# A change to a kernel

A Trainium2 kernel in Tile. Each change is traced through the code before it is run; then its result is given, and at the end why.

## The inputs

From the reference program:

~~~python
D_MODEL = 1024
BATCH = 1
SEQ = 1024
DEPTH = 1
DEC_BATCH = 1
DEC_SEQ = 512
PAST_LEN = 128
HEAD_DIM = 64
DIL_PAIRS = ((128, 1), (512, 4), (2048, 16))
HEADS_PER_DIL = 4
N_ATTN_HEADS = HEADS_PER_DIL * len(DIL_PAIRS)
ATTN_WIDTH = N_ATTN_HEADS * HEAD_DIM
N_GMLP_GROUPS = 4
GMLP_GROUP_DIM = 64
GMLP_WIDTH = N_GMLP_GROUPS * GMLP_GROUP_DIM
GMLP_CHUNK = 128
MIX_WIDTH = ATTN_WIDTH + GMLP_WIDTH
IN_WIDTH = 3 * ATTN_WIDTH + 2 * GMLP_WIDTH
D_FF = ((-(-8 * D_MODEL // 3) + 255) // 256) * 256
N_MOD = 6
RMS_EPS = 1e-6
LN_EPS = 1e-5
NEG_INF = -1e30
kernel_name = "hybrid_dilated_attn_gmlp_encoder"
_drawn_inputs = setup_inputs
def setup_inputs(seed: int = 0) -> dict:
    key = jax.random.key(seed)
    ks = jax.random.split(key, 18)
    f32 = jnp.float32
    nrm = lambda k, shape, s: jax.random.normal(k, shape, f32) * s
    gain = lambda k, shape: 1.0 + 0.02 * jax.random.normal(k, shape, f32)
    return {
        "x_prompt": jax.random.normal(ks[0], (BATCH, SEQ, D_MODEL), f32),
        "x_sample": jax.random.normal(ks[1], (DEC_BATCH, DEC_SEQ, D_MODEL), f32),
        "c_prompt": jax.random.normal(ks[2], (BATCH, D_MODEL), f32),
        "c_sample": jax.random.normal(ks[3], (DEC_BATCH, D_MODEL), f32),
        "w_ada": nrm(ks[4], (DEPTH, D_MODEL, N_MOD * D_MODEL), 0.5 * D_MODEL ** -0.5),
        "b_ada": nrm(ks[5], (DEPTH, N_MOD * D_MODEL), 0.02),
        "g_pre_mix": gain(ks[6], (DEPTH, D_MODEL)),
        "w_in": nrm(ks[7], (DEPTH, D_MODEL, IN_WIDTH), D_MODEL ** -0.5),
        "w_s": nrm(ks[8], (DEPTH, N_GMLP_GROUPS, GMLP_CHUNK, GMLP_CHUNK), GMLP_CHUNK ** -0.5),
        "b_s": gain(ks[9], (DEPTH, N_GMLP_GROUPS, GMLP_CHUNK)),
        "g_gmlp": gain(ks[10], (DEPTH, GMLP_WIDTH)),
        "w_out": nrm(ks[11], (DEPTH, MIX_WIDTH, D_MODEL), MIX_WIDTH ** -0.5),
        "g_post_mix": gain(ks[12], (DEPTH, D_MODEL)),
        "g_pre_ffn": gain(ks[13], (DEPTH, D_MODEL)),
        "w_gu": nrm(ks[14], (DEPTH, D_MODEL, 2 * D_FF), D_MODEL ** -0.5),
        "w_down": nrm(ks[15], (DEPTH, D_FF, D_MODEL), D_FF ** -0.5),
        "g_post_ffn": gain(ks[16], (DEPTH, D_MODEL)),
    }
def setup_inputs(seed=0):
    import zlib
    import numpy as np
    out = dict(_drawn_inputs(seed))
    spreads = {}
    factors = {'g_pre_mix': 6.865,
     'b_s': 30.847,
     'g_gmlp': 28.344,
     'g_post_mix': 8.0,
     'g_pre_ffn': 19.714,
     'g_post_ffn': 33.803}
    for name, (base, spread) in spreads.items():
        noise = np.random.default_rng([zlib.crc32(name.encode()), seed]).standard_normal(out[name].shape)
        drawn = base * np.exp(spread * noise) if base else spread * noise
        out[name] = __import__('jax').numpy.asarray(drawn.astype(out[name].dtype))
    for name, factor in factors.items():
        out[name] = (out[name] * factor).astype(out[name].dtype)
    return out
~~~

## The kernel

This version passes the check below. Parts that the changes do not touch are left out, as marked.

~~~python
import math
from contextlib import ExitStack
import numpy as np
import concourse.bass as bass
import concourse.tile as tile
from concourse import bass_isa, mybir
F32 = mybir.dt.float32
F32R = mybir.dt.float32r
I32 = mybir.dt.int32
AF = mybir.ActivationFunctionType
ALU = mybir.AluOpType
AX = mybir.AxisListType
PSUM = bass.MemoryType.PSUM
DRAM = bass.MemoryType.DRAM
RED = bass_isa.ReduceOp
D = 1024
KC = 8
NG = 3
TG = 512
DFF = 2816
NJ = DFF // 128
RMS_EPS = 1e-6
LN_EPS = 1e-5
NEG = -1e30
GELU_C = math.sqrt(2.0 / math.pi)
GELU_A = 0.044715
RSQRT_MAGIC = 0x5F3759DF
def alibi(h):
    return float(np.float32(2.0) ** (np.float32(-8.0) * np.float32(h + 1) / np.float32(12)))
def distance_tables():
    k = np.arange(128)[:, None]
    out = []
    w = np.arange(256)[None, :]
    d = np.abs(w - 64 - k)
    out.append(np.where(d <= 64, -d, NEG))
    for b in (-1, 0, 1):
        n = np.arange(128)[None, :]
        d = np.abs(2 * (n - k) + b)
        out.append(np.where(d <= 64, -4 * d, NEG))
    n = np.arange(128)[None, :]
    d = np.abs(n - k)
    out.append(np.where((n - k) % 2 == 0, -8 * d, NEG))
    out.append(np.where((n - k) % 4 == 0, -4 * d, NEG))
    return np.concatenate([np.asarray(o, np.float32) for o in out], axis=1)
def v3(ap, w):
    return ap.rearrange("p (a b) -> p a b", b=w)
def weave(a, b):
    todo = [a, b]
    while todo:
        g = todo.pop(0)
        try:
            next(g)
        except StopIteration:
            continue
        todo.append(g)
        yield
class Group:
    def __init__(self, halves, st, c):
        self.halves = halves
        self.n = TG * len(halves)
        self.st = st
        self.nt = self.n // 128
        self.c = c
class Layer:
    def __init__(self, tc, ctx, a):
        self.tc = tc
        self.nc = tc.nc
        self.a = a
        self.P = Group([0, 1], 8, 0)
        self.S = Group([2], 4, 1)
        pool = lambda name, **kw: ctx.enter_context(tc.tile_pool(name=name, bufs=1, **kw))
        self.cp = pool("cp")
        self.sb = pool("sb")
        self.ps = pool("ps", space=PSUM)
        self.dr = pool("dr", space=DRAM)
        self.mix = self.dr.tile([NG, KC, 128, TG], F32, name="mix")
        self.x1 = self.dr.tile([NG, 128, KC, TG], F32, name="x1")
        self.h = {}
        self.rs2 = {}
        self.pending = []
        self.wlo = 0
        self.ready = {}
        self.ada_due = -RATE[3]
        self.back = []
        self.ada = iter(())
    BUFS = dict(wraw=4, whl=4, h=16, sc=5, qk=4, v=5, st=3, vm=2, pp=2, ta=3, tb=2, tj=1, xc=2, acc=2, rs=2, rq=4, gs=2)
    def t(self, tag, shape, dt=F32):
        return self.sb.tile(shape, dt, tag=tag, name=tag, bufs=self.BUFS[tag])
    def t4(self, tag, dt=F32):
        return self.t(tag, [128, 1024], dt)
    def t2(self, tag, dt=F32):
        return self.t(tag, [128, 512], dt)
    PBUFS = dict(mm=4, st=2, pv=2)
    def p(self, tag):
        return self.ps.tile([128, 512], F32, tag="p" + tag, name="p" + tag, bufs=self.PBUFS[tag])
    def tick(self, n):
        if n < 0:
            self.flush()
        while n and self.back:
            if next(self.back[0], self) is self:
                self.back.pop(0)
            else:
                n -= 1
    def flush(self):
        todo, self.pending = self.pending, []
        with self.tc.high_priority(offset=EARLY["s"]):
            for f in todo:
                f()
    def split(self, hi, lo, src, eng=None):
        self.nc.scalar.copy(hi, src)
        (eng or self.nc.vector).tensor_tensor(out=lo, in0=src, in1=hi.bitcast(F32), op=ALU.subtract)
    def weights(self, src, n=1024, share=0):
        ws = []
        for o in range(0, n, 512):
            e = min(512, n - o)
            w = self.t("whl", [128, 2, 512], F32R)
            raw = self.t2("wraw")
            self.nc.sync.dma_start(out=raw[:, :e], in_=src[:, o:o + e])
            self.wlo = (self.wlo + share) % 4
            eng = self.nc.gpsimd if self.wlo < share else self.nc.vector
            self.split(w[:, 0, :e], w[:, 1, :e], raw[:, :e], eng)
            ws.append(w)
        return ws
    def mm(self, out, lhsT, rhs, start, stop=True):
        self.nc.tensor.matmul(out, lhsT, rhs, start=start, stop=stop, skip_group_check=True)
    def mm3(self, out, w, kcs, hs, first=True, last=True):
        n = len(kcs)
        for i, (k, hk) in enumerate(zip(kcs, hs)):
            o = slice(128 * (k % 4), 128 * (k % 4) + 128)
            wh, wl = w[k // 4][:, 0, o], w[k // 4][:, 1, o]
            self.mm(out, wh, hk[:, 0], first and i == 0, False)
            self.mm(out, wh, hk[:, 1], False, False)
            self.mm(out, wl, hk[:, 0], False, last and i == n - 1)
    def rsqrt(self, y, v, t, ss, scale, eps):
        nc = self.nc
        nc.vector.tensor_scalar(out=v, in0=ss, scalar1=scale, scalar2=eps, op0=ALU.mult, op1=ALU.add)
        nc.vector.tensor_scalar(out=y.bitcast(I32), in0=v.bitcast(I32), scalar1=1, scalar2=None,
                                op0=ALU.arith_shift_right)
        nc.vector.tensor_scalar(out=y.bitcast(I32), in0=y.bitcast(I32), scalar1=-1, scalar2=RSQRT_MAGIC,
                                op0=ALU.mult, op1=ALU.add)
        for _ in range(3):
            nc.vector.tensor_tensor(out=t, in0=y, in1=y, op=ALU.mult)
            nc.vector.scalar_tensor_tensor(out=t, in0=v, scalar=-0.5, in1=t, op0=ALU.mult, op1=ALU.mult)
            nc.vector.scalar_tensor_tensor(out=y, in0=t, scalar=1.5, in1=y, op0=ALU.add, op1=ALU.mult)
    def square_sum(self, squares):
        nc = self.nc
        acc = self.t2("acc")
        for i, sq in enumerate(squares):
            if i == 0:
                sq(acc)
            else:
                t = self.t2("ta")
                sq(t)
                nc.vector.tensor_tensor(out=acc, in0=acc, in1=t, op=ALU.add)
        return acc
    def rms_slow(self, ss):
        self.nc.gpsimd.partition_all_reduce(ss, ss, channels=128, reduce_op=RED.add)
        y = self.t("rs", [128, 512])
        self.rsqrt(y, self.t2("tb"), self.t2("tb"), ss, 1.0 / D, RMS_EPS)
        return y
    def rms(self, ss, keep=True):
        with self.tc.high_priority(offset=EARLY["r"]):
            return self.rms_now(ss, keep)
    def rms_now(self, ss, keep):
        nc = self.nc
        n = ss.shape[-1] // 128
        ps = self.p("st")
        for i in range(n):
            self.mm(ps[:, 2 * i:2 * i + 2], ss[:, 128 * i:128 * i + 128], self.ones.broadcast_to((128, 2)), i == 0)
        y = self.t("rq", [128, 4])[:, :n]
        nc.vector.tensor_scalar(out=y, in0=ps[:, 0:2 * n:2], scalar1=1.0 / D, scalar2=RMS_EPS, op0=ALU.mult, op1=ALU.add)
        nc.gpsimd.tensor_tensor(out=y, in0=y, in1=self.half8[:, :n], op=ALU.pow)
        return self.spread(y, keep) if keep is not None else y
    def spread(self, y, keep):
        nc = self.nc
        n = y.shape[-1]
        dg = self.t2("tb")
        ps = self.p("st")
        for i in range(n):
            o = slice(128 * i, 128 * i + 128)
            nc.scalar.activation(dg[:, o], self.ident, AF.Copy, scale=y[:, i:i + 1])
            self.mm(ps[:, o], self.ones.broadcast_to((128, 128)), dg[:, o], i == 0)
        if not keep:
            return ps
        rs = self.t("rs", [128, 512])
        nc.scalar.copy(rs, ps)
        return rs
    def load_chunk(self, src, tag="xc"):
        x = self.t2(tag)
        self.nc.sync.dma_start(out=x, in_=src)
        return x
    def constants(self):
        nc, a, cp = self.nc, self.a, self.cp
        self.par = cp.tile([128, 96], F32, name="par")
        nc.sync.dma_start(out=self.par, in_=a["par"])
        self.cst = cp.tile([128, 128 + 896], F32, name="cst")
        nc.scalar.dma_start(out=self.cst[:, 0:128], in_=a["cst"][:, 0:128])
        c = self.cst
        self.ident = c[:, 0:128]
        o = 128
        self.D0, self.D1, self.D2 = c[:, o:o + 256], c[:, o + 256:o + 640], c[:, o + 640:o + 768]
        self.D2s = c[:, o + 768:o + 896]
        p = self.par
        self.gains = [p[:, 8 * i:8 * i + 8] for i in range(4)]
        self.b_ada = p[:, 32:80].rearrange("p (m k) -> p m k", k=8)
        cT = v3(p[:, 80:96], 2)
        self.mod = cp.tile([128, 6, 8, 2], F32, name="mod")
        self.G = [cp.tile([128, 8, 2], F32, name=f"G{i}") for i in range(4)]
        self.part = cp.tile([128, 8, 2], F32, name="part")
        self.sbc = cp.tile([128, 2, 512], F32, name="sbc")
        self.ones = cp.tile([128, 1], F32, name="ones")
        nc.gpsimd.memset(self.ones, 1.0)
        self.half8 = cp.tile([128, 8], F32, name="half8")
        nc.gpsimd.memset(self.half8, -0.5)
        self.sil = cp.tile([128, 8, 2], F32, name="sil")
        th = cp.tile([128, 8, 2], F32, name="th")
        nc.scalar.activation(th, cT, AF.Tanh, scale=0.5)
        nc.vector.scalar_tensor_tensor(out=th, in0=th, scalar=1.0, in1=cT, op0=ALU.add, op1=ALU.mult)
        nc.vector.tensor_scalar(out=self.sil, in0=th, scalar1=0.5, scalar2=None, op0=ALU.mult)
    def gmlp_constants(self):
        wraw = self.t2("xc")
        self.nc.sync.dma_start(out=wraw, in_=self.a["ws"])
        self.wsp = self.t("v", [128, 4, 2, 128], F32R)
        self.split(self.wsp[:, :, 0], self.wsp[:, :, 1], v3(wraw, 128))
        self.row = self.t("vm", [128, 264])
        self.nc.sync.dma_start(out=self.row, in_=self.a["row"])
    def finish_mod(self, m, ks):
        nc = self.nc
        for g in range(2):
            nc.vector.tensor_tensor(out=self.mod[:, m, ks, g], in0=self.mod[:, m, ks, g],
                                    in1=self.b_ada[:, m, ks], op=ALU.add)
            i, gain, one = {1: (0, 0, 1.0), 2: (1, 1, 0.0), 4: (2, 2, 1.0), 5: (3, 3, 0.0)}.get(m, (None,) * 3)
            if i is not None:
                nc.vector.scalar_tensor_tensor(out=self.G[i][:, ks, g], in0=self.mod[:, m, ks, g], scalar=one,
                                               in1=self.gains[gain][:, ks], op0=ALU.add, op1=ALU.mult)
    def ada_first(self):
        nc = self.nc
        z = []
        for i in range(2):
            t = self.t("v", [128, 4, 256])
            nc.vector.memset(t, 0.0)
            nc.vector.tensor_copy(t[:, :, 96:98], self.sil[:, 4 * i:4 * i + 4])
            z.append(t)
        for ch in range(4):
            ps = self.p("st")
            for pc in range(4):
                w = self.t("h", [128, 2, 4, 128])
                nc.sync.dma_start(out=w, in_=self.a["wada1"][ch, pc])
                for k2 in range(2):
                    kc = 2 * pc + k2
                    for q in range(4):
                        self.mm(ps[:, 0:128], z[kc // 4][:, kc % 4, 96 - 32 * q:224 - 32 * q], w[:, k2, q],
                                kc == 0 and q == 0, kc == 7 and q == 3)
            tr = self.t2("pp")
            nc.vector.transpose(out=tr[:, 0:128], in_=ps[:, 0:128])
            ks = slice(2 * ch, 2 * ch + 2)
            nc.vector.tensor_copy(self.mod[:, 0:2, ks, :],
                                  tr[:, 0:128].rearrange("p (m k i) -> p m k i", m=2, k=2)[:, :, :, 0:2])
            self.finish_mod(0, ks)
            self.finish_mod(1, ks)
            yield
    def ada_rest(self, ms):
        nc = self.nc
        for hf in range(2):
            for g in range(2):
                t = self.t2("tj")
                s = self.sbc[:, g]
                nc.sync.dma_start(out=s, in_=self.a["crow"][:, g, 512 * hf:512 * hf + 512])
                nc.scalar.activation(t, s, AF.Tanh, scale=0.5)
                nc.vector.scalar_tensor_tensor(out=s, in0=t, scalar=1.0, in1=s, op0=ALU.add, op1=ALU.mult)
                nc.vector.tensor_scalar(out=s, in0=s, scalar1=0.5, scalar2=None, op0=ALU.mult)
            for m in ms:
                for kc in range(8):
                    w = self.t2("wraw")
                    nc.sync.dma_start(out=w, in_=self.a["wada2"][m - 2, kc, :, 512 * hf:512 * hf + 512])
                    for g in range(2):
                        o = self.part[:, kc, g:g + 1] if hf else self.mod[:, m, kc, g:g + 1]
                        nc.vector.scalar_tensor_tensor(out=w if g else self.t2("tj"), in0=w, scalar=1.0,
                                                       in1=self.sbc[:, g], op0=ALU.mult, op1=ALU.mult, accum_out=o)
                    yield
                if hf:
                    nc.vector.tensor_tensor(out=self.mod[:, m], in0=self.mod[:, m], in1=self.part, op=ALU.add)
                    self.finish_mod(m, slice(0, 8))
    def x_stats(self, load):
        nc = self.nc
        def sq(kc):
            def f(out):
                nc.scalar.activation(out, load(kc), AF.Square)
            return f
        return self.rms(self.square_sum([sq(kc) for kc in range(KC)]))
    def x_stats_behind(self, load, rs, gi):
        nc = self.nc
        acc = self.t2("acc")
        for kc in range(KC):
            x = load(kc)
            if kc == 0:
                nc.scalar.activation(acc, x, AF.Square)
            else:
                nc.scalar.activation(x, x, AF.Square)
                nc.vector.tensor_tensor(out=acc, in0=acc, in1=x, op=ALU.add)
            yield
        rs[gi] = self.rms(acc)
    def alongside(self, g):
        self.back.insert(0, weave(self.back.pop(0), g) if self.back else g)
    def modulate(self, load, rs, G, sh, c, hs, eng):
        nc = self.nc
        eng = [nc.gpsimd if e == 'P' else nc.vector for e in eng]
        for kc in range(KC):
            x = load(kc)
            t = self.t2("tb")
            nc.vector.tensor_tensor(out=t, in0=x, in1=rs, op=ALU.mult)
            h = self.t("h", [128, 2, 512], F32R)
            nc.scalar.activation(t, t, AF.Identity, bias=sh[:, kc, c:c + 1], scale=G[:, kc, c:c + 1])
            self.split(h[:, 0], h[:, 1], t, eng[kc % len(eng)])
            hs.append(h)
            yield
    def chunks(self, src):
        return lambda kc: self.load_chunk(src[:, kc])
    def resident(self, src, tags):
        ts = []
        for i, tag in enumerate(tags):
            t = self.t(tag, [128, 2, 512])
            self.nc.sync.dma_start(out=t, in_=src[:, 2 * i:2 * i + 2])
            ts.append(t)
        return lambda kc: ts[kc // 2][:, kc % 2]
    def make_h(self, gi, rs, load, eng):
        self.h[gi] = []
        return self.modulate(load, rs, self.G[0], self.mod[:, 0], 0 if gi < 2 else 1, self.h[gi], eng)
    def project(self, grp, tiles, steps, between=None):
        ws = [self.ready.pop(ti, None) or self.weights(self.a["win"][ti], share=SHARE[grp.c]) for ti, _, _ in tiles]
        for hf, gi in enumerate(grp.halves):
            if hf and between:
                between()
            for w, (_, evac, after) in zip(ws, tiles):
                ps = self.p("mm")
                self.mm3(ps, w, range(KC), self.h[gi])
                self.flush()
                with self.tc.high_priority(offset=EARLY["e"]):
                    evac(hf, ps)
                self.tick(steps)
                if hf == len(grp.halves) - 1:
                    self.pending.append(after)
        self.more_ada(len(tiles) * RATE[grp.c])
    def more_ada(self, n):
        self.ada_due += n
        while self.ada_due >= 1:
            self.ada_due -= 1
            next(self.ada, None)
    def qk_tile(self, grp, s, g, sc):
        nc = self.nc
        n, st = grp.n, grp.st
        qhl = []
        def evac(hf, ps):
            if not qhl:
                qhl.extend(self.t4("qk", F32R) for _ in range(3))
            Q, H, L = qhl
            def dst(t, r):
                if g == 0:
                    return t[r, 512 * hf:512 * hf + 512]
                k = 512 // st
                return t[r, :n].rearrange("p (c n) -> p c n", c=st)[:, :, k * hf:k * hf + k]
            def src(r):
                return ps[r] if g == 0 else ps[r].rearrange("p (n c) -> p c n", c=st)
# ... lines 364 to 372 left out
    def window(self, grp, T):
        lo, hi = 128 * T - 64, 128 * T + 192
        return max(lo, 0), min(hi, grp.n), lo
    def biased(self, out, table, slope, ps):
        self.nc.vector.scalar_tensor_tensor(out=out, in0=table, scalar=slope, in1=ps, op0=ALU.mult, op1=ALU.add)
    def scores(self, grp, s, g, qhl, sc):
        Q, H, L = qhl
# ... lines 380 to 382 left out
        if g == 0:
            for j in range(nt // 2):
                ps = self.p("st")
                for i in range(2):
                    T = 2 * j + i
# ... lines 388 to 393 left out
                e1 = 192 if j == nt // 2 - 1 else 256
                if e0 == 0 and e1 == 256:
                    self.biased(v3(dst, 256), self.D0[:, None, :].broadcast_to((128, 2, 256)), slope, v3(ps, 256))
                else:
                    self.biased(dst[:, e0:256], self.D0[:, e0:256], slope, ps[:, e0:256])
                    self.biased(dst[:, 256:256 + e1], self.D0[:, 0:e1], slope, ps[:, 256:256 + e1])
        elif g == 1 and grp is self.P:
            Qv = Q.rearrange("p (b r n) -> p r b n", b=2, r=4)
            for r in range(4):
# ... lines 403 to 426 left out
    def v_tile(self, grp, ti, strided, out):
        nc = self.nc
        vT = []
        def evac(hf, ps):
            if not vT:
                vT.append(self.t4("vm"))
            nc.scalar.copy(vT[0][:, 512 * hf:512 * hf + 512], ps)
        def after():
            out.extend(self.t("v", [128, 8, 128], F32R) for _ in range(2))
            for b in range(grp.nt // 4):
                ps = self.p("st")
                for i in range(4):
                    T = 4 * b + i
                    src = vT[0][:, T:grp.n:grp.st] if strided else vT[0][:, 128 * T:128 * T + 128]
                    nc.tensor.transpose(ps[:, 128 * i:128 * i + 128], src, self.ident)
                pv = v3(ps, 128)
                for j in range(2):
                    o = out[j][:, 4 * b:4 * b + 4]
                    self.split(o[:, :, 0:64], o[:, :, 64:128], pv[:, :, 64 * j:64 * j + 64])
        return ti, evac, after
    def natural(self, grp, t):
        if grp is self.P:
            return (t.rearrange("p (n b r) -> p r b n", b=2, r=4), t.rearrange("p (n c) -> p c n", c=8))
        v = t[:, :512].rearrange("p (n c) -> p c n", c=4)
        return v, v
# ... lines 452 to 480 left out
        def sub(o, m):
            nc.vector.tensor_tensor(out=o, in0=o, in1=m, op=ALU.subtract)
# ... lines 483 to 516 left out
    def softmax(self, grp, sc, out):
# ... lines 518 to 521 left out
        M = self.t4("st")
# ... lines 523 to 527 left out
        R = self.t4("st")
# ... lines 529 to 531 left out
    def invert(self, grp, R):
        nc = self.nc
        n, m = grp.n, grp.n // 2
        f = self.t2("tb")
        nc.scalar.copy(f[0:64, :m], R[0:64, :m])
        nc.scalar.copy(f[64:128, :m], R[64:128, m:n])
        nc.vector.reciprocal(out=f[:, :m], in_=f[:, :m])
        nc.scalar.copy(R[0:64, :m], f[0:64, :m])
        nc.scalar.copy(R[0:64, m:n], f[64:128, :m])
    def split_p(self, src):
        pp = self.t("pp", [128, 2, 512], F32R)
        n = src.shape[-1]
        with self.tc.high_priority(offset=EARLY["p"]):
            self.split(pp[:, 0, :n], pp[:, 1, :n], src, self.nc.gpsimd)
        return pp
    def weighted(self, pv, out, R):
        nc = self.nc
        t = self.t2("tb")
        nc.scalar.copy(t[0:64], pv[64:128])
        nc.vector.tensor_tensor(out=t[0:64], in0=pv[0:64], in1=t[0:64], op=ALU.add)
        nc.gpsimd.tensor_tensor(out=out, in0=t[0:64] if len(out.shape) == 2 else self.like(t[0:64], out),
                                in1=R, op=ALU.mult)
    def like(self, t, out):
        if len(out.shape) == 3:
            return t.rearrange("p (a b) -> p a b", a=out.shape[1])
        return t.rearrange("p (a b c) -> p a b c", a=out.shape[1], b=out.shape[2])
    def store_mix(self, grp, s, g, mt):
        nc = self.nc
        o = 64 * (s % 2)
        for hf, gi in enumerate(grp.halves):
            nc.sync.dma_start(out=self.mix[gi, 2 * g + s // 2, o:o + 64, :], in_=mt[0:64, 512 * hf:512 * hf + 512])
    def values(self, grp, s, sc, rr, vs):
        n, nt = grp.n, grp.nt
        pvs = [self.p("pv") for _ in grp.halves]
        seen = set()
        def group0(j, pp, e0):
            for i in range(2):
                T = 2 * j + i
                q0, q1, base = self.window(grp, T)
                for b in range(len(pvs)):
                    a0, a1 = max(q0, 512 * b), min(q1, 512 * b + 512)
                    if a0 >= a1:
                        continue
                    for part in range(2):
# ... lines 576 to 578 left out
                        seen.add(b)
        last = None
        for j in range(nt // 2):
            t = sc[0][j // 2]
# ... lines 583 to 592 left out
        R = rr[0]
        self.invert(grp, R)
        mt = self.t4("vm")
        for b in range(len(pvs)):
            self.weighted(pvs[b], mt[0:64, 512 * b:512 * b + 512], R[0:64, 512 * b:512 * b + 512])
            yield
        self.store_mix(grp, s, 0, mt)
        R1, R2 = self.natural(grp, R)
        for g in (1, 2):
            mt = self.t4("vm")
            m1, m2 = self.natural(grp, mt)
            if g == 1 and grp is self.P:
                for i in range(2):
                    pv = self.p("pv")
                    pps = []
                    for r in range(2):
                        pps.append(self.split_p(sc[1][i][:, 512 * r:512 * r + 512]))
                        yield
                    for r, pp in enumerate(pps):
                        for bk in range(2):
                            for part in range(2):
                                self.mm(pv[:, 256 * r:256 * r + 256], vs(1)[:, 2 * i + r + 4 * bk],
                                        pp[:, part, 256 * bk:256 * bk + 256], r == 0 and bk == 0 and part == 0)
                    yield
                    self.weighted(pv, m1[0:64, 2 * i:2 * i + 2], R1[0:64, 2 * i:2 * i + 2])
                    yield
            else:
                for b in range(grp.st // 4):
                    pv = self.p("pv")
                    pp = self.split_p(sc[g][:, 512 * b:512 * b + 512])
                    yield
                    for i in range(4):
                        for part in range(2):
                            self.mm(pv[:, 128 * i:128 * i + 128], vs(g)[:, 4 * b + i],
                                    pp[:, part, 128 * i:128 * i + 128], i == 0 and part == 0)
                    yield
                    self.weighted(pv, m2[0:64, 4 * b:4 * b + 4], R2[0:64, 4 * b:4 * b + 4])
                    yield
            self.store_mix(grp, s, g, mt)
    def attention_slot(self, grp, s, keep, steps, between=None):
        sc = {}
        tiles = []
        for g in range(3):
            if grp is self.P:
                sc[g] = [self.t4("sc") for _ in range(2)] if g < 2 else self.t4("sc")
            elif g == 0:
                sc[0] = [self.t4("sc")]
            elif g == 1:
                both = self.t4("sc")
                sc[1], sc[2] = both[:, 0:512], both[:, 512:1024]
            tiles.append(self.qk_tile(grp, s, g, sc))
        v12 = []
        def behind():
            rr = []
            yield from self.softmax(grp, sc, rr)
            while not v12:
                yield
            yield from self.values(grp, s, sc, rr, lambda g: v0[s % 2] if g == 0 else v12[g - 1])
        scored = tiles[-1][2]
        def after():
            scored()
            self.back.append(behind())
        tiles[-1] = tiles[-1][:2] + (after,)
        if s % 2 == 0:
            keep[0] = []
            tiles.append(self.v_tile(grp, 16 + s // 2, False, keep[0]))
        v0 = keep[0]
        tiles.append(self.v_tile(grp, 12 + s, True, v12))
        if grp is self.P and s == 0:
            tiles = [tiles[i] for i in FIRST]
            tiles[:2] = [tiles[:2]]
            tiles[1:] = [[t] for t in tiles[1:]]
        else:
            tiles = [[t] for t in tiles]
        if between:
            tiles[-2:] = [tiles[-2] + tiles[-1]]
        for t in tiles:
            self.project(grp, t, steps, between if t is tiles[-1] else None)
    def gelu2(self, ps, tag):
        nc = self.nc
        t = self.t2(tag)
        nc.scalar.activation(t, ps, AF.Square)
        nc.scalar.activation(t, t, AF.Copy, bias=GELU_C, scale=GELU_A * GELU_C)
        nc.vector.tensor_tensor(out=t, in0=t, in1=ps, op=ALU.mult)
        nc.scalar.activation(t, t, AF.Tanh)
        nc.vector.scalar_tensor_tensor(out=t, in0=t, scalar=1.0, in1=ps, op0=ALU.add, op1=ALU.mult)
        return t
    def gmlp(self, gi, steps):
        nc = self.nc
        self.gmlp_constants()
        wv = [self.weights(self.a["wgv"][i], share=SHARE[2]) for i in range(2)]
        ws = []
        for b in range(2):
            ps = self.p("mm")
            for i in range(2):
                T = 2 * b + i
                for kc in range(KC):
                    hk = self.h[gi][kc][:, :, 128 * T:128 * T + 128]
                    wk = wv[kc // 4][kc % 4 // 2][:, :, 256 * (kc % 2):256 * (kc % 2) + 256]
                    o = ps[:, 256 * i:256 * i + 256]
                    self.mm(o, hk[:, 0], wk[:, 0], i == 0 and kc == 0)
                    self.mm(o, hk[:, 1], wk[:, 0], False)
                    self.mm(o, hk[:, 0], wk[:, 1], False)
            self.flush()
            ws.append(self.gelu2(ps, "ta"))
            self.tick(steps)
        vhs = []
        for b in range(2):
# ... lines 701 to 703 left out
            nc.vector.tensor_reduce(out=st[:, 0], in_=w3, op=ALU.add, axis=AX.X)
            nc.vector.tensor_scalar(out=st[:, 0], in0=st[:, 0], scalar1=1.0 / 64, scalar2=None, op0=ALU.mult)
            bc = lambda t: t[:, :, None].broadcast_to((128, 8, 64))
            nc.vector.tensor_tensor(out=w3, in0=w3, in1=bc(st[:, 0]), op=ALU.subtract)
            sq = self.p("st")
# ... lines 709 to 718 left out
        for j in range(2):
            w = self.weights(self.a["win"][18 + j], share=SHARE[2])
            ps = self.p("mm")
            self.mm3(ps, w, range(KC), self.h[gi])
            us.append(self.gelu2(ps, "acc"))
        cc = self.t("st", [128, 2, 512])
        for T in range(4):
            pv = self.p("st")
            for g in range(4):
                lhsT = vhs[T // 2][:, 4 * (T % 2) + g].rearrange("p a b -> p (a b)")
                for part in range(2):
                    self.mm(pv[:, 128 * g:128 * g + 128], lhsT, self.wsp[:, g, part], g == 0 and part == 0)
            t = self.t2("ta")
            nc.scalar.copy(t[0:64], pv[64:128])
            pq = pv.rearrange("p (j g t) -> p j g t", j=2, g=2)
            tq = t.rearrange("p (j g t) -> p j g t", j=2, g=2)
            for g2 in range(2):
                nc.vector.tensor_tensor(out=cc[64 * g2:64 * g2 + 64, :, 128 * T:128 * T + 128],
                                        in0=pq[0:64, :, g2], in1=tq[0:64, :, g2], op=ALU.add)
        for j in range(2):
            nc.vector.scalar_tensor_tensor(
                out=v3(cc[:, j], 128), in0=v3(cc[:, j], 128), scalar=self.row[:, 256 + j:257 + j],
                in1=self.row[:, None, 128 * j:128 * j + 128].broadcast_to((128, 4, 128)),
                op0=ALU.mult, op1=ALU.add)
            nc.vector.scalar_tensor_tensor(out=us[j], in0=cc[:, j], scalar=0.5, in1=us[j], op0=ALU.mult, op1=ALU.mult)
            nc.sync.dma_start(out=self.mix[gi, 6 + j], in_=us[j])
        self.tick(2 * steps)
    def post(self, gi, product, G, xsrc, dst, follow, steps):
        nc = self.nc
        c = 0 if gi < 2 else 1
        last = gi == NG - 1 and not follow
        ys = []
        def sq(mt):
            def f(out):
                ps = product(mt)
                if mt % 2 == 0:
                    ys.append(self.t("sc", [128, 2, 512]))
                nc.scalar.activation(ys[-1][:, mt % 2], ps, AF.Copy, scale=G[:, mt, c:c + 1])
                nc.scalar.activation(out, ps, AF.Square)
                self.tick(steps)
            return f
        xs = self.resident(xsrc, ["h"] * 4) if last else None
        ss = self.square_sum([sq(mt) for mt in range(KC)])
        def fin(mt, rs):
            def f(out):
                y = ys[mt // 2][:, mt % 2]
                x = xs(mt) if last else self.load_chunk(xsrc[:, mt], "pp")
                nc.vector.tensor_tensor(out=y, in0=y, in1=rs, op=ALU.mult)
                eng = nc.gpsimd if last and mt % 2 == 0 and mt < 7 else nc.vector
                eng.tensor_tensor(out=y, in0=y, in1=x, op=ALU.add)
                nc.sync.dma_start(out=dst[:, mt], in_=y)
                if out is not None:
                    nc.scalar.activation(out, y, AF.Square)
            return f
        def behind():
            rs = self.rms(ss, keep=follow) if follow or last else self.rms_slow(ss)
            yield
            fs = [fin(mt, rs) for mt in range(KC)]
            if follow:
                t = self.t2("acc")
                for i, f in enumerate(fs):
                    if i == 0:
                        f(t)
                    else:
                        t1 = self.t2("tb")
                        f(t1)
                        nc.vector.tensor_tensor(out=t, in0=t, in1=t1, op=ALU.add)
                    yield
                self.rs2[gi] = self.rms(t, keep=None)
            else:
                for f in fs:
                    f(None)
                    yield
        self.back.append(behind())
    def mix_in(self, gi, hs):
        for kc in range(KC):
            x = self.load_chunk(self.mix[gi, kc])
            h = self.t("h", [128, 2, 512], F32R)
            self.split(h[:, 0], h[:, 1], x, self.nc.gpsimd)
            hs.append(h)
            yield
    def out_proj(self, gi, hs, steps):
        def product(mt):
            w = self.weights(self.a["wout"][mt], share=SHARE[3])
            ps = self.p("mm")
            self.mm3(ps, w, range(KC), hs)
            self.flush()
            self.more_ada(RATE[2])
            return ps
        self.post(gi, product, self.G[1], self.a["x"][gi], self.x1[gi], True, steps)
    HID = ["v"] * 5 + ["qk"] * 4 + ["st"] * 3 + ["vm"] * 2 + ["h"] * 8
    def ffn_in(self, gi, hs):
        yield from self.modulate(self.chunks(self.x1[gi]), self.spread(self.rs2[gi], True), self.G[2], self.mod[:, 3],
                                 0 if gi < 2 else 1, hs, H3)
    def ffn(self, gi, h2, nxt):
        nc = self.nc
        hid = []
        for j in range(NJ):
            if j >= 4:
                next(self.ada, None)
            ps = []
            for i in range(2):
                w = self.weights(self.a["wgu"][2 * j + i])
                p = self.p("mm")
                self.mm3(p, w, range(KC), h2)
                ps.append(p)
            t = self.t2("ta")
            nc.scalar.activation(t, ps[0], AF.Tanh, scale=0.5)
            nc.vector.scalar_tensor_tensor(out=t, in0=t, scalar=1.0, in1=ps[0], op0=ALU.add, op1=ALU.mult)
            nc.vector.scalar_tensor_tensor(out=t, in0=t, scalar=0.5, in1=ps[1], op0=ALU.mult, op1=ALU.mult)
            h = self.t(self.HID[j], [128, 2, 512], F32R)
            self.split(h[:, 0], h[:, 1], t)
            hid.append(h)
            self.tick(1)
        if nxt is not None:
            self.back.append(self.ffn_in(gi + 1, nxt))
        def product(mt):
            ps = self.p("mm")
            for k0 in range(0, NJ, 8):
                n = min(8, NJ - k0)
                w = self.weights(self.a["wdn"][mt, :, 128 * k0:128 * (k0 + n)], 128 * n)
                self.mm3(ps, w, range(n), hid[k0:k0 + n], k0 == 0, k0 + n == NJ)
            return ps
        self.post(gi, product, self.G[3], self.x1[gi], self.a["y"][gi], False, 2)
    def run(self):
        self.constants()
        ada = self.ada_first()
        next(ada)
        load = [self.resident(self.a["x"][0], ["st", "st", "st", "qk"])]
        next(ada)
        rs = {0: self.x_stats(load[0])}
        next(ada)
        for ti in [(0, 1, 2, 16, 12)[i] for i in FIRST[:2]]:
            self.ready[ti] = self.weights(self.a["win"][ti], share=SHARE[0])
        next(ada)
        load.append(self.resident(self.a["x"][1], ["v", "v", "v", "vm"]))
        self.back.append(self.make_h(0, rs[0], load[0], H01))
        self.tick(-1)
        self.nc.sync.dma_start(out=self.cst[:, 128:], in_=self.a["cst"][:, 128:])
        self.back.append(self.make_h(1, self.x_stats(load[1]), load[1], H01))
        self.tick(-1)
        self.ada = self.ada_rest((2, 3, 4))
        keep = {}
        def next_group():
            self.alongside(self.make_h(2, rs[2], self.chunks(self.a["x"][2]), H2))
            self.tick(NT)
        for s in range(4):
            if s == XS:
                self.alongside(self.x_stats_behind(self.chunks(self.a["x"][2]), rs, 2))
            self.attention_slot(self.P, s, keep, 4, next_group if s == 3 else None)
            if s in GM:
                self.gmlp(GM.index(s), GS)
        hs = [[], [], []]
        for s in range(4):
            if s == 3:
                self.back.append(self.mix_in(0, hs[0]))
            self.attention_slot(self.S, s, keep, 6)
            if s == GM2:
                self.gmlp(2, GS)
        self.tick(-1)
        self.back.append(self.mix_in(1, hs[1]))
        self.out_proj(0, hs[0], 4)
        self.back.append(self.mix_in(2, hs[2]))
        self.out_proj(1, hs[1], 4)
        for _ in self.ada:
            pass
        h2 = [[], [], []]
        self.back.append(weave(self.back.pop(), self.ffn_in(0, h2[0])))
        self.out_proj(2, hs[2], 4)
        self.tick(-1)
        self.ada = self.ada_rest((5,))
        for gi in range(NG):
            self.ffn(gi, h2[gi], h2[gi + 1] if gi + 1 < NG else None)
        self.tick(-1)
SHARE = (4, 2, 2, 2)
RATE = (1.25, 1, 1, 4)
XS = 3
FIRST = (3, 4, 0, 1, 2)
H01 = 'P'
H2 = 'V'
H3 = 'P'
EARLY = dict(e=1, r=1, s=1, p=1)
GM = (0, 2)
GM2 = 2
GS = 4
NT = 8
def lay_out(inp):
    f = lambda n: np.asarray(inp[n])
    a = {}
    x = np.concatenate([f("x_prompt").reshape(-1, D), f("x_sample").reshape(-1, D)], 0)
    a["x"] = x.reshape(NG, TG, KC, 128).transpose(0, 3, 2, 1)
    cols = lambda v: v.reshape(-1, 128).T
    c = np.stack([f("c_prompt").reshape(D), f("c_sample").reshape(D)], 1)
    a["par"] = np.concatenate(
        [cols(f(n).reshape(-1)) for n in ("g_pre_mix", "g_post_mix", "g_pre_ffn", "g_post_ffn", "b_ada")]
        + [c.reshape(KC, 128, 2).transpose(1, 0, 2).reshape(128, 16)], 1)
    a["cst"] = np.concatenate([np.eye(128, dtype=np.float32), distance_tables()], 1)
    bs = f("b_s")[0].reshape(2, 2, 1, 128)
    bs = np.broadcast_to(bs, (2, 2, 64, 128)).transpose(1, 2, 0, 3).reshape(128, 256)
    gm = f("g_gmlp").reshape(2, 128).T
    a["row"] = np.concatenate([bs, gm, np.zeros((128, 6), np.float32)], 1)
    a["ws"] = f("w_s")[0].transpose(2, 0, 1).reshape(128, 512)
    wa = f("w_ada")[0].reshape(KC, 128, 6, KC, 128)
    w1 = wa[:, :, 0:2].reshape(4, 2, 128, 2, 4, 2, 4, 32)
    a["wada1"] = w1.transpose(4, 0, 2, 1, 6, 3, 5, 7).reshape(4, 4, 128, 2, 4, 128)
    a["wada2"] = wa[:, :, 2:6].reshape(D, 4, KC, 128).transpose(1, 2, 3, 0)
    a["crow"] = np.broadcast_to(c.T.reshape(1, 2, D), (128, 2, D))
    wi = f("w_in")[0]
    mt = lambda w: w.reshape(-1, 128, w.shape[1]).transpose(1, 0, 2).reshape(128, -1)
    hd = lambda b, h: wi[:, b + 64 * h:b + 64 * h + 64]
    tiles = [np.concatenate([hd(0, 4 * g + s), hd(768, 4 * g + s)], 1) for s in range(4) for g in range(3)]
    tiles += [np.concatenate([hd(1536, 4 + s), hd(1536, 8 + s)], 1) for s in range(4)]
    tiles += [np.concatenate([hd(1536, s), hd(1536, s + 1)], 1) for s in (0, 2)]
    tiles += [wi[:, 2304 + 128 * j:2432 + 128 * j] for j in range(2)]
    a["win"] = np.stack([mt(t) for t in tiles])
    a["wgv"] = np.stack([mt(wi[512 * i:512 * i + 512, 2560:2816]) for i in range(2)])
    wo = f("w_out")[0]
    a["wout"] = np.stack([mt(wo[:, 128 * i:128 * i + 128]) for i in range(8)])
    wg = f("w_gu")[0]
    a["wgu"] = np.stack([mt(wg[:, b + 128 * j:b + 128 * j + 128]) for j in range(NJ) for b in (0, DFF)])
    wd = f("w_down")[0]
    a["wdn"] = np.stack([mt(wd[:, 128 * i:128 * i + 128]) for i in range(8)])
    return {k: np.ascontiguousarray(v) for k, v in a.items()}
def build(tc, a):
    with ExitStack() as ctx:
        Layer(tc, ctx, a).run()
def kernel(**inputs):
    import concourse.bacc as bacc
    from concourse.bass_utils import run_bass_kernel_spmd
    a = lay_out(inputs)
    nc = bacc.Bacc("TRN2", target_bir_lowering=False, num_devices=1)
    aps = {k: nc.dram_tensor("in_" + k, v.shape, mybir.dt.from_np(v.dtype), kind="ExternalInput").ap()
           for k, v in a.items()}
    aps["y"] = nc.dram_tensor("out_y", (NG, 128, KC, TG), F32, kind="ExternalOutput").ap()
    with tile.TileContext(nc, schedule_with_timeline_sim=True) as tc:
        build(tc, aps)
    r = run_bass_kernel_spmd(nc, [{"in_" + k: v for k, v in a.items()}], core_ids=[0])
    y = np.asarray(r.results[0]["out_y"]).transpose(0, 3, 2, 1).reshape(NG * TG, D)
    return (np.ascontiguousarray(y[:1024]).reshape(1, 1024, D), np.ascontiguousarray(y[1024:]).reshape(1, 512, D))
~~~

## The check

Each version is built for the chip and then run in the instruction-level simulator with its race detector on. The run must end, and the outputs must be finite and agree with the reference within bounds. A version can fail by a data race, a semaphore race, a deadlock, NaN or inf, wrong values, a read of memory that it has not written, or a refusal by the build. The simulator fills memory that was never written with NaN and refuses most reads of bytes that still belong to an earlier tile. Tile gives a tile its slot at its first write; tiles of one tag take their slots in the order in which the code first writes them, while other ready work may be reordered; a deadlock over slots is found when the kernel is built.

## Change 1, to the kernel above

~~~diff
--- before.py
+++ after.py
@@ -66,8 +66,8 @@
         self.tc = tc
         self.nc = tc.nc
         self.a = a
-        self.P = Group([0, 1], 8, 0)
-        self.S = Group([2], 4, 1)
+        self.P = Group([1, 2], 8, 0)
+        self.S = Group([0], 4, 1)
         pool = lambda name, **kw: ctx.enter_context(tc.tile_pool(name=name, bufs=1, **kw))
         self.cp = pool("cp")
         self.sb = pool("sb")
@@ -290,7 +290,7 @@
         return self.rms(self.square_sum([sq(kc) for kc in range(KC)]))
     def x_stats_behind(self, load, rs, gi):
         nc = self.nc
-        acc = self.t2("acc")
+        acc = self.t2("rs")
         for kc in range(KC):
             x = load(kc)
             if kc == 0:
@@ -299,7 +299,7 @@
                 nc.scalar.activation(x, x, AF.Square)
                 nc.vector.tensor_tensor(out=acc, in0=acc, in1=x, op=ALU.add)
             yield
-        rs[gi] = self.rms(acc)
+        rs[gi] = self.rms(acc, keep=None)
     def alongside(self, g):
         self.back.insert(0, weave(self.back.pop(0), g) if self.back else g)
     def modulate(self, load, rs, G, sh, c, hs, eng):
@@ -325,7 +325,7 @@
         return lambda kc: ts[kc // 2][:, kc % 2]
     def make_h(self, gi, rs, load, eng):
         self.h[gi] = []
-        return self.modulate(load, rs, self.G[0], self.mod[:, 0], 0 if gi < 2 else 1, self.h[gi], eng)
+        return self.modulate(load, rs, self.G[0], self.mod[:, 0], 0 if gi else 1, self.h[gi], eng)
     def project(self, grp, tiles, steps, between=None):
         ws = [self.ready.pop(ti, None) or self.weights(self.a["win"][ti], share=SHARE[grp.c]) for ti, _, _ in tiles]
         for hf, gi in enumerate(grp.halves):
@@ -629,7 +629,7 @@
                     self.weighted(pv, m2[0:64, 4 * b:4 * b + 4], R2[0:64, 4 * b:4 * b + 4])
                     yield
             self.store_mix(grp, s, g, mt)
-    def attention_slot(self, grp, s, keep, steps, between=None):
+    def attention_slot(self, grp, s, keep, steps, begin=None, end=None):
         sc = {}
         tiles = []
         for g in range(3):
@@ -658,16 +658,15 @@
             tiles.append(self.v_tile(grp, 16 + s // 2, False, keep[0]))
         v0 = keep[0]
         tiles.append(self.v_tile(grp, 12 + s, True, v12))
-        if grp is self.P and s == 0:
-            tiles = [tiles[i] for i in FIRST]
-            tiles[:2] = [tiles[:2]]
-            tiles[1:] = [[t] for t in tiles[1:]]
-        else:
-            tiles = [[t] for t in tiles]
-        if between:
+        if s == 0:
+            tiles = [tiles[i] for i in FIRST[grp.c]]
+        tiles = [[t] for t in tiles]
+        if begin:
+            tiles[:2] = [tiles[0] + tiles[1]]
+        if end:
             tiles[-2:] = [tiles[-2] + tiles[-1]]
-        for t in tiles:
-            self.project(grp, t, steps, between if t is tiles[-1] else None)
+        for i, t in enumerate(tiles):
+            self.project(grp, t, steps, begin if i == 0 else end if i == len(tiles) - 1 else None)
     def gelu2(self, ps, tag):
         nc = self.nc
         t = self.t2(tag)
@@ -745,7 +744,7 @@
         self.tick(2 * steps)
     def post(self, gi, product, G, xsrc, dst, follow, steps):
         nc = self.nc
-        c = 0 if gi < 2 else 1
+        c = 0 if gi else 1
         last = gi == NG - 1 and not follow
         ys = []
         def sq(mt):
@@ -809,7 +808,7 @@
     HID = ["v"] * 5 + ["qk"] * 4 + ["st"] * 3 + ["vm"] * 2 + ["h"] * 8
     def ffn_in(self, gi, hs):
         yield from self.modulate(self.chunks(self.x1[gi]), self.spread(self.rs2[gi], True), self.G[2], self.mod[:, 3],
-                                 0 if gi < 2 else 1, hs, H3)
+                                 0 if gi else 1, hs, H3)
     def ffn(self, gi, h2, nxt):
         nc = self.nc
         hid = []
@@ -844,40 +843,43 @@
         self.constants()
         ada = self.ada_first()
         next(ada)
-        load = [self.resident(self.a["x"][0], ["st", "st", "st", "qk"])]
+        load = self.resident(self.a["x"][0], ["st", "st", "st", "qk"])
         next(ada)
-        rs = {0: self.x_stats(load[0])}
+        rs = {0: self.x_stats(load)}
+        for ti in [(0, 1, 2, 16, 12)[i] for i in FIRST[1][:2]]:
+            self.ready[ti] = self.weights(self.a["win"][ti], share=SHARE[1])
         next(ada)
-        for ti in [(0, 1, 2, 16, 12)[i] for i in FIRST[:2]]:
-            self.ready[ti] = self.weights(self.a["win"][ti], share=SHARE[0])
         next(ada)
-        load.append(self.resident(self.a["x"][1], ["v", "v", "v", "vm"]))
-        self.back.append(self.make_h(0, rs[0], load[0], H01))
+        self.back.append(self.make_h(0, rs[0], load, H0))
         self.tick(-1)
         self.nc.sync.dma_start(out=self.cst[:, 128:], in_=self.a["cst"][:, 128:])
-        self.back.append(self.make_h(1, self.x_stats(load[1]), load[1], H01))
-        self.tick(-1)
         self.ada = self.ada_rest((2, 3, 4))
         keep = {}
+        for s in range(4):
+            for gi in (1, 2):
+                if s == XS[gi - 1]:
+                    self.alongside(self.x_stats_behind(self.chunks(self.a["x"][gi]), rs, gi))
+            if s == 3:
+                self.alongside(self.make_h(1, self.spread(rs[1], True), self.chunks(self.a["x"][1]), H1))
+            self.attention_slot(self.S, s, keep, ST[0])
+            if s == GM[0]:
+                self.gmlp(0, GS)
+        hs = [[], [], []]
+        def second_half():
+            self.alongside(self.make_h(2, self.spread(rs[2], True), self.chunks(self.a["x"][2]), H2))
+            self.tick(NT)
         def next_group():
-            self.alongside(self.make_h(2, rs[2], self.chunks(self.a["x"][2]), H2))
+            self.alongside(self.mix_in(0, hs[0]))
             self.tick(NT)
         for s in range(4):
-            if s == XS:
-                self.alongside(self.x_stats_behind(self.chunks(self.a["x"][2]), rs, 2))
-            self.attention_slot(self.P, s, keep, 4, next_group if s == 3 else None)
-            if s in GM:
-                self.gmlp(GM.index(s), GS)
-        hs = [[], [], []]
-        for s in range(4):
-            if s == 3:
-                self.back.append(self.mix_in(0, hs[0]))
-            self.attention_slot(self.S, s, keep, 6)
-            if s == GM2:
-                self.gmlp(2, GS)
+            self.attention_slot(self.P, s, keep, ST[1], second_half if s == 0 else None, next_group if s == 3 else None)
+            for gi in (1, 2):
+                if s == GM[gi]:
+                    self.gmlp(gi, GS)
+        self.tick(BT)
+        self.out_proj(0, hs[0], ST[2])
+        self.back.append(self.mix_in(1, hs[1]))
         self.tick(-1)
-        self.back.append(self.mix_in(1, hs[1]))
-        self.out_proj(0, hs[0], 4)
         self.back.append(self.mix_in(2, hs[2]))
         self.out_proj(1, hs[1], 4)
         for _ in self.ada:
@@ -892,20 +894,22 @@
         self.tick(-1)
 SHARE = (4, 2, 2, 2)
 RATE = (1.25, 1, 1, 4)
-XS = 3
-FIRST = (3, 4, 0, 1, 2)
-H01 = 'P'
+XS = (0, 1)
+FIRST = ((3, 4, 0, 1, 2), (3, 4, 0, 1, 2))
+BT = 0
+ST = (6, 4, 6)
+H0 = 'P'
+H1 = 'P'
 H2 = 'V'
 H3 = 'P'
 EARLY = dict(e=1, r=1, s=1, p=1)
-GM = (0, 2)
-GM2 = 2
+GM = (2, 0, 2)
 GS = 4
 NT = 8
 def lay_out(inp):
     f = lambda n: np.asarray(inp[n])
     a = {}
-    x = np.concatenate([f("x_prompt").reshape(-1, D), f("x_sample").reshape(-1, D)], 0)
+    x = np.concatenate([f("x_sample").reshape(-1, D), f("x_prompt").reshape(-1, D)], 0)
     a["x"] = x.reshape(NG, TG, KC, 128).transpose(0, 3, 2, 1)
     cols = lambda v: v.reshape(-1, 128).T
     c = np.stack([f("c_prompt").reshape(D), f("c_sample").reshape(D)], 1)
@@ -954,4 +958,4 @@
         build(tc, aps)
     r = run_bass_kernel_spmd(nc, [{"in_" + k: v for k, v in a.items()}], core_ids=[0])
     y = np.asarray(r.results[0]["out_y"]).transpose(0, 3, 2, 1).reshape(NG * TG, D)
-    return (np.ascontiguousarray(y[:1024]).reshape(1, 1024, D), np.ascontiguousarray(y[1024:]).reshape(1, 512, D))
+    return (np.ascontiguousarray(y[512:]).reshape(1, 1024, D), np.ascontiguousarray(y[:512]).reshape(1, 512, D))
~~~

### Trace

1. Hunks in order.
   - `Group([1, 2], 8, 0)` and `Group([0], 4, 1)`: the sample is now x[0] and runs first.
   - `x_stats_behind`: accumulator moves from tag `acc` to `rs`, and `keep=None` leaves a 4-column `rq` tile.
   - `make_h`, `post`, `ffn_in`: column index becomes `0 if gi else 1`.
   - `attention_slot`: `between` becomes `begin` and `end`; `FIRST` applies at s == 0 of both groups.
   - `run`: S slots, then P slots, then out projections. `second_half` makes h[2] inside the first P project.
   - Constants, `lay_out` and the output slices follow the new order.

2. Are the group indices consistent? `lay_out` puts x_sample in rows 0..511, so gi 0 is the sample. `c` is stacked prompt, sample, so column 1 belongs to gi 0, and `0 if gi else 1` gives that. The return takes `y[512:]` as prompt and `y[:512]` as sample. `SHARE[grp.c]` and `RATE[grp.c]` still have two valid entries. This agrees.

3. Tag `rs`, 2 buffers. `x_stats(load)` writes rs[0]; `tick(-1)` runs make_h(0) to its end. Two stats accumulators follow, then two `spread` results. Each accumulator is last read by `rms` before the later spreads. Tag `rq`, 4 buffers: one for the x[0] statistics, then rs[1], rs[2], rs2[0]; rs2[1] reuses the first, whose reader is long finished. `spread` takes n = 4 from the tile, with the shapes rs2 uses. No cycle here.

4. Are rs[1] and rs[2] set before use? `x_stats_behind` has 8 yields. At S s=0 there are 5 tiles at `tick(6)`, 30 steps, so rs[1] exists. At s=1 the second stats generator stands before behind-0 in `back`; tile 1 takes 6 steps of it, tile 2 takes 2 and the end sets rs[2]. The first spread is at S s=3, the second in P s=0. Both names are written in time.

5. Preloaded weights: `FIRST[1][:2]` selects tiles 16 and 12, four `whl` tiles of 4. They are popped by the first two S projects, and no other `weights` call stands between. In P s=0 the pair is merged, so again four `whl` tiles are held across both halves; `second_half` allocates none. Closed by `self.ready.pop(ti, None)`.

6. Is `mod` ready? All four `next(ada)` run before make_h(0). `ada_rest` needs 33 steps to finish m=2. `ada_due` starts at -4; S adds 5+4+5+4 = 18, P adds 18 × 1.25 = 22.5, so 36 whole steps happen before `out_proj(0)`. G[1] is ready; the steps in `out_proj(0)` and `out_proj(1)` finish m=3 and 4 before ffn_in.

7. Tag `h`, 16 slots: h[0] and h[1] fill them, and h[2] reuses h[0]'s. The last readers of h[0] are S s=3 and gmlp(0) at s=2, both issued earlier. mix_in(0) reuses h[1]'s, last read in hf=0 before `end`. The slot order holds.

8. Is h[1] complete at P s=0? behind-2 is added at tile 4 of S s=2 and has 12 ticks there plus 16 in gmlp(0). make_h(1) then has 24 ticks in S s=3, enough for 8 chunks even if it alternates with a remainder.

9. Is h[2] complete when hf=1 of the first P project reads it? `begin` calls `alongside(make_h(2, ...))`, then `tick(8)`, and `mm3(ps, w, range(KC), self.h[gi])` follows at once. make_h needs 8 steps for 8 chunks. If `back` is empty, it gets all 8. If `back` holds work, `weave` alternates and make_h gets fewer. `zip(kcs, hs)` stops silently at the shorter list, so a short list drops terms of the contraction.

10. What does `back` hold then? The S s=3 tiles are qk0, qk1, qk2, v15. The flush in the v15 project runs `scored()` and appends behind-3; `tick(6)` follows. v15's own `after`, which fills `v12`, stays pending until the flush of P's first tile. P hf=0 then gives `tick(4)` twice. Behind-3 thus gets at most 14 steps, and `while not v12` holds `values` to the last 8 of them.

11. Count of `values` yields for S: one after `weighted` of group 0, three for g=1, three for g=2: 7 printed. The group-0 loop runs nt // 2 = 2 trips; its body is partly left out, as is `softmax`. The printed `last = None` before the loop suggests a pipelined body with a yield per trip, but that is not shown. With 7 or 8 yields in all, and softmax in 6, `back` has only an ended generator and make_h gets 8. With 9, one yield remains: the weave spends one tick on it, make_h gets 7 chunks, and the v16 tile's second half omits kc = 7. More softmax yields than 6 make the shortage larger.

12. Contrast with the other woven hand-over. `next_group` ticks 8 and then the two merged tiles tick 4 each, 16 in all, before `out_proj(0)` reads hs[0]. Sixteen alternating steps give mix_in(0) its 8 chunks. The new `second_half` has only 8 before its reader, so the margin that covers weaving is absent.

13. Consequence of a short list: the `ps` columns still get a start matmul from i == 0, so the values are finite. The vT tile for heads 0 and 1 in the second half of the prompt lacks up to half of its contraction. No access is unordered and none is unwritten; later tiles read more of the list as it grows.

14. Other shared tags: P's v16 `after` wants two `v` tiles while S holds four of five. The closure keeps the S `v0`, and the remaining reads need neither `whl` nor new `v` tiles, so a cycle is not visible.

15. Weighing: layout, modulation, weights and slots hold. The exposed place is `second_half`: eight ticks for eight chunks, shared with a behind-3 that has had only 8 steps since `v12` was filled. One or two unseen yields decide it, and the structure of the loop makes them likely. The forecast is finite but wrong output from a truncated `zip`; the alternative is a pass, if the omitted lines yield at most once.

Verdict before the run: it gives wrong values (chance of passing: 36 in 100).

### Result

The version deadlocked.

~~~text
DeadlockException: Deadlock detected!
Tile whl_2473 (needed by I-2476, InstTensorCopy from kernel.py::110) is waiting for a slot of tag 'whl' (without tag= or offset=, a tile's tag is its name) of pool 'sb' (bufs=4); all of that tag's slots are held by whl_2169, whl_2179, whl_2184, whl_2468.
Tile wraw_2685 (needed by I-2686, InstDMACopy from kernel.py::118) is waiting for a slot of tag 'wraw' (without tag= or offset=, a tile's tag is its name) of pool 'sb' (bufs=4); all of that tag's slots are held by wraw_2474, wraw_2569, wraw_2574, wraw_2680.
Tile vm_2283 (needed by I-2287, InstTensorTensor from kernel.py::552) is waiting for a slot of tag 'vm' (without tag= or offset=, a tile's tag is its name) of pool 'sb' (bufs=2); all of that tag's slots are held by vm_2225, vm_2264.
Tile xc_2356 (needed by I-2357, InstDMACopy from kernel.py::190) is waiting for a slot of tag 'xc' (without tag= or offset=, a tile's tag is its name) of pool 'sb' (bufs=2); all of that tag's slots are held by xc_2326, xc_2340.
Tile tb_2328 (needed by I-2329, InstTensorTensor from kernel.py::311) is waiting for a slot of tag 'tb' (without tag= or offset=, a tile's tag is its name) of pool 'sb' (bufs=2); all of that tag's slots are held by tb_2284, tb_2322.
If the tiles on a line above must be live at the same time, raise bufs= for their tag or give some of them another tag.
  line 957, in kernel: with tile.TileContext(nc, schedule_with_timeline_sim=True) as tc:
~~~

## Trying a fix

From the count of tiles, `vm_2225` and `vm_2264` are likely the two `vT` tiles of the merged v16 and v12 projection, held until its second half. Slot 3 of S still owes values: `weighted` cannot write `mt` `vm_2283`, so `tb_2284` and likely `tb_2322` stay held. `modulate` needs `tb_2328` for h[2], which that second half reads: a cycle. The `whl`, `wraw` and `xc` lines are stuck behind it. The merge through `begin` with `second_half` set it off. A repair must trace S's remaining work, after its pending `after`, before the P `vT` tiles; that also gives `second_half` all 8 ticks. More `vm` slots would leave that list short. `BT = 0` makes a like hand-over: `ys` takes `sc` while slot 3 of P still owes reads.

~~~diff
--- before.py
+++ after.py
@@ -865,4 +865,5 @@
             if s == GM[0]:
                 self.gmlp(0, GS)
+        self.tick(-1)
         hs = [[], [], []]
         def second_half():
@@ -897,5 +898,5 @@
 XS = (0, 1)
 FIRST = ((3, 4, 0, 1, 2), (3, 4, 0, 1, 2))
-BT = 0
+BT = -1
 ST = (6, 4, 6)
 H0 = 'P'
~~~

The first `tick(-1)` flushes v15's `after`, fills `v12` and empties `back`, so every `mt` of S precedes the P `vT` tiles and `make_h(2)` meets only free `tb` slots. With `back` empty, `tick(8)` yields all 8 chunks. `BT = -1` restores the drain that stood before the first `out_proj`, so `ys` finds free `sc` slots. Omitted softmax lines and the new order of `rs` and `h` tiles may hide another fault; a pass is more likely than not. Chance of passing: 77 in 100.

The patched version passed the check.

The pass confirms that draining S before P breaks the cycle; it was not run on a chip. The patch cures the fault, giving up the weaving of S's last slot into the code of P's first. Neither hunk was tested alone, so the `sc` hazard is unproven, and the `BT` hunk gives up the weaving of P's last slot into `out_proj(0)`. "A repair must trace S's remaining work" first is too strict: it leaves out another order, or more slots with more ticks. "`make_h(2)` meets only free `tb` slots" is false: `spread(rs[2], True)` takes one first, for `dg`.

## Why change 1 failed

The rule that decides the case is in the message: a tile waits while all slots of its tag are held. `vm` and `tb` have two buffers each, and the merged pair's `vT` tiles fill `vm` until the second half is copied in and `after` has transposed it. The numbers bear this out: the pair's `weights` end at 2188, the first tile's `ps` and 24 matmuls at 2213, and v15's `after` takes 11 more (three tiles, four transposes, four instructions of `split`), so the next tile, `vm_2225`, is the first `vT`.

Before the change the same two tiles were merged at s == 0, but without a hand-over: `tick(-1)` had finished h[0] and h[1], and no `values` was woven between the halves.

On a chip. The build stops while the instructions are being ordered, so no program exists and nothing reaches a chip.

The trace in hindsight. Step 14 is where it went wrong: it counts `v`, notes `whl`, and ends "a cycle is not visible". `vm` was never counted, although step 10 had already placed the last S slot's `values` in the ticks of P's first half, before the second. Step 15 repeats the error in "slots hold". The printed `BUFS` has `vm=2` and `tb=2`, so that count was available before the run. Step 3 also miscounts `rq`: `post` calls `self.rms(ss, keep=follow)` before it sets `rs2[gi]`, and that call takes an `rq` tile too. So `rs2[0]`, not `rs2[1]`, reuses the first slot. This played no part in the deadlock.

Step 12 compared the two hand-overs only by ticks. At `next_group` the pair is a `qk_tile` and one `v_tile`, so one `vm` slot stays free for `mt`.

Steps 9 to 11 and 15 forecast wrong values by a short h[2] through `zip`, from yields not printed. The message fits the short list: `weights` numbers its `whl` tiles five apart, so the pair's are `whl_2169`, `whl_2174`, `whl_2179` and `whl_2184`. `whl_2174`, chunks 4 to 7 of the pair's first tile, is no longer held although `modulate` is still stuck, so the second half of that tile likely never read it. Whether it would have given wrong values was not tested: the build stopped first, and the patched version empties `back` before P, which removes both the cycle and the short list.

To carry over. When a change puts other work between the first write of some tiles and their last read, count for each tag the tiles held across the gap plus those the other work writes first there. Then follow what a blocked writer itself still holds: if the last read of the held tiles needs one of those slots, there is a cycle.
